# A change to a kernel

A Trainium2 kernel in raw Bass. Each change is traced through the code before it is run; then its result is given, and at the end why.

## The inputs

From the reference program:

~~~python
D_MODEL = 1024
BATCH = 1
SEQ = 256
DEPTH = 1
D_MIX = 512
N_BRANCH = 3
GLA_HEADS = 4
GLA_DK = 64
GLA_DV = 128
GLA_RANK = 16
GLA_TAU = 16.0
GLA_CHUNK = 64
POOL_WINDOWS = (2, 4, 8, 16)
POOL_GROUPS = 4
POOL_GC = D_MIX // POOL_GROUPS
MOBA_HEADS = 8
MOBA_DH = D_MIX // MOBA_HEADS
MOBA_BLOCK = 256
MOBA_TOPK = 3
MOBA_QBLOCK = 128
D_FF = -(-8 * D_MODEL // (3 * 256)) * 256
EPS = 1e-6
NEG = -1e30
IN_SIZES = (GLA_HEADS * GLA_DK, GLA_HEADS * GLA_DK, GLA_HEADS * GLA_DV, GLA_RANK,
            GLA_HEADS * GLA_DV, D_MIX, D_MIX, D_MIX, D_MIX, N_BRANCH * D_MODEL)
D_IN = sum(IN_SIZES)
D_FF_2 = 2816
HEAD_DIM = 64
NSA_HEADS = 8
NSA_KV_GROUPS = 2
NSA_HPG = NSA_HEADS // NSA_KV_GROUPS
CMP_BLOCK = 32
CMP_STRIDE = 16
CMP_HIDDEN = 256
SEL_BLOCK = 64
SEL_TOP_N = 16
SEL_Q_BLOCK = 64
WINDOW = 512
WIN_Q_BLOCK = 128
FOX_HEADS = 8
FOX_Q_BLOCK = 128
MEM_LEN = 256
MEM_HEADS = 4
MEM_HEAD_DIM = D_MODEL // MEM_HEADS
NUM_BUCKETS = 32
MAX_DISTANCE = 128
RMS_EPS = 1e-6
def setup_inputs(seed=0):
    out = dict(first_inputs(seed))
    for name, value in second_inputs(seed + 1).items():
        if name != "x":
            out[name + "_2"] = value
    return out
def setup_inputs(seed=0):
    import zlib
    import numpy as np
    out = dict(_drawn_inputs(seed))
    spreads = {}
    factors = {'gla_b_g': 2.933,
     'ffn1_norm_2': 8.0,
     'mix_norm_2': 8.0,
     'cmp_pos_k_2': 8.0,
     'cmp_pos_v_2': 3.42,
     'mem_q_norm_2': 8.0,
     'mem_kv_norm_2': 8.0,
     'ffn2_norm_2': 23.991,
     'final_norm_2': 8.378}
    for name, (base, spread) in spreads.items():
        noise = np.random.default_rng([zlib.crc32(name.encode()), seed]).standard_normal(out[name].shape)
        drawn = base * np.exp(spread * noise) if base else spread * noise
        out[name] = __import__('jax').numpy.asarray(drawn.astype(out[name].dtype))
    for name, factor in factors.items():
        out[name] = (out[name] * factor).astype(out[name].dtype)
    return out
~~~

## The kernel

This version passes the check below. Parts that the changes do not touch are left out, as marked.

~~~python
import itertools
from contextlib import ExitStack
import numpy as np
import concourse.bass as bass
from concourse import mybir
F32 = mybir.dt.float32
F32R = mybir.dt.float32r
U8 = mybir.dt.uint8
ALU = mybir.AluOpType
ACT = mybir.ActivationFunctionType
AX = mybir.AxisListType.X
NEG = -1e30
EPS = 1e-6
T = 256
D = 1024
# ... lines 16 to 21 left out
def _cols(*spans):
    return np.concatenate([np.arange(a, b) for a, b in spans])
def weight_chunks():
    out = []
    def add(name, weight, cols, rows):
        out.append((name, weight, cols, rows))
    def halves(name, weight, rows):
        for n in range(2):
            add(f"{name}{n}", weight, _cols((512 * n, 512 * n + 512)), rows)
# ... lines 31 to 56 left out
    for n in range(4):
        add(f"gg{n}", w, _cols((2848 + 512 * n, 3360 + 512 * n)), D)
    for n in range(4):
        add(f"mkv{n}", "mem_w_kv_2", _cols((512 * n, 512 * n + 512)), D)
# ... lines 61 to 67 stand in the diff
def unit_plan():
    units, chunks, at, held = [], {}, 0, []
    for name, weight, cols, rows in weight_chunks():
# ... lines 71 to 80 stand in the diff
            at += 128 * k * n
        held = []
    return units, chunks, at
MASKS = [1, 2, 4, 8, 16, 32, 64]
C_ID, C_CM, C_INV, C_ROW, C_RST = 0, 128, 512, 576, 577
C_ALL = 577 + 256
def constants():
# ... lines 88 to 103 left out
    for qb in range(2):
# ... lines 105 to 116 left out
    sel = np.zeros((8, 8, 128), f)
    for h in range(8):
        sel[h, h] = -1
# ... lines 120 to 129 left out
    def did(self, *key):
        self.n += 1
        if Signal.counting:
            self.value[key] = self.n
        assert self.value[key] == self.n, (self.sem.name, key)
        return self.sem, 1
    def at(self, *key):
        return self.sem, self.value.get(key, 0) if Signal.counting else self.value[key]
# ... lines 138 to 140 left out
    def at(self):
        return self.sem, 16 * self.times
# ... lines 143 to 145 left out
    def wait_ge(self, sem, value):
        if self.seen.get(sem.name, 0) < value:
            self.seen[sem.name] = value
            self.e.wait_ge(sem, value)
# ... lines 150 to 155 left out
class Banks:
# ... lines 157 to 161 left out
    def take(self, ring, *key):
        first, n = (0, 4) if ring == "big" else (4, 4)
        b = first + self.turn[ring] % n
        self.turn[ring] += 1
        self.uses[b] += 1
        self.where[key] = (b, self.uses[b])
        return self.tiles[b]
    def tile(self, *key):
        return self.tiles[self.where.get(key, (4, 1))[0]]
    def empty(self, *key):
        b, n = self.where[key]
        return self.sem_out[b], n - 1
    def full(self, *key):
        b, n = self.where.get(key, (4, 0))
        return self.sem_full[b], n
    def filled(self, *key):
        return self.sem_full[self.where[key][0]], 1
    def out(self, *key):
        b, n = self.where.get(key, (4, 0))
        return self.sem_out[b], n
    def emptied(self, *key):
        return self.sem_out[self.where.get(key, (4, 0))[0]], 1
class Split:
    def __init__(self, hi, lo, first, ready, second=None):
        self.hi, self.lo, self.first, self.ready, self.second = hi, lo, first, ready, second
    def of(self, f, n):
        hi, lo, first = self.second if self.second and f >= 4 else (self.hi, self.lo, self.first)
# ... lines 189 to 191 left out
    def l(self, k):
        return self.of(k, 1)[1][:, 0, :]
PRODUCTS = {"qk": ("b", "n0"), "g1": ("s", "n0"), "gv": ("a", "n0"), "gr": ("a", "n0"), "pu": ("b", "n0"),
# ... lines 195 to 201 stand in the diff
    PRODUCTS[f"gg{_n}"] = ("a", "n3")
for _n in range(2):
    for _name, _of in (("br0", "gla"), ("br1", "pool"), ("br2", "yc"), ("wo", "mixed"), ("up1", "ofox"), ("up0", "onsa"),
                       ("mo", "y"), ("co", "co"), ("f0dn", "f0"), ("f1dn", "f1"), ("f2dn", "f2")):
        PRODUCTS[f"{_name}{_n}"] = ("a", _of)
for _n in range(11):
    for _name, _of in (("f0", "n1"), ("f1", "n2"), ("f2", "n6")):
# ... lines 209 to 215 stand in the diff
    STEPS[f"first{_i}"], STEPS[f"second{_i}"] = 1, 4
for _i in range(3):
    for _n in range(11):
        STEPS[f"turn{_i}_{_n}"] = 3
THEN = {"moba": "yc", "fox": "sel", "sel": "win"}
def order(chunks, n_units):
    left, split = {}, [0]
# ... lines 223 to 226 left out
    def tick():
        for name in list(left):
            yield "step", name, 0, 0
            left[name] -= 1
            if not left[name]:
                del left[name]
                if name in THEN:
                    spawn(THEN[name])
    def drain(*names):
        names = names or tuple(left)
        while any(n in left for n in names):
            yield from tick()
    def spawn(name):
        left[name] = STEPS[name]
    def do(name):
        yield "do", name, 0, 0
    def product(name, mid={}):
        for j, u in enumerate(chunks[name]):
            yield from split_to(u + AHEAD)
            if j in mid:
                yield from mid[j]()
            yield "unit", name, j, u
            yield from tick()
        yield "end", name, 0, 0
    def at_once(name):
        def mid():
            spawn(name)
            yield from tick()
        return mid
    def ffn(i, mid={}):
# ... lines 257 to 274 stand in the diff
    yield from do("half0_1")
    yield from split_to(AHEAD)
    yield from do("squares0")
# ... lines 278 to 286 left out
    moba = False
    for n in range(6):
        yield from product(f"gt{n}")
        if not moba and "gla" not in left:
            spawn("moba")
            moba = True
    yield from drain()
    if not moba:
        spawn("moba")
        yield from drain()
    for n in range(2):
# ... lines 298 to 304 stand in the diff
    yield from do("row2")
    yield from product("f0dn0", {10: drain})
    yield from product("f0dn1")
# ... lines 308 to 311 left out
    yield from product("f1dn0", {10: drain})
    spawn("first3")
    yield from product("f1dn1")
    yield from drain()
# ... lines 316 to 323 left out
    yield from drain("memory")
# ... lines 325 to 331 left out
    yield from drain("fox")
# ... lines 333 to 336 left out
    yield from drain("cmp", "sel", "win")
    spawn("onsa")
    yield from product("up11")
    yield from product("up00")
    spawn("y_first")
# ... lines 342 to 354 stand in the diff
    spawn("end_first")
    yield from product("f2dn1")
    yield from drain()
    yield from do("end")
def build(nc, io):
    with ExitStack() as ctx:
# ... lines 361 to 367 left out
            def new(self, name, shape, dt=F32, off=None):
                size = (int(np.prod(shape[1:])) * (1 if dt == U8 else 4) + 31) // 32 * 32
                o = self.off if off is None else off
                if off is None:
                    self.off += size
                assert max(self.off, o + size) <= limit, (name, self.off - limit)
                return nc.alloc_sbuf_tensor_at(self.tag + name, shape, dt, offset=o)
# ... lines 375 to 393 left out
        ident = cst[:, C_ID:C_ID + 128]
# ... lines 395 to 418 left out
        mixed = m1.new("mixed", [128, 2, D], off=r1)
# ... lines 420 to 422 left out
        yc = m1.new("yc", [128, 2, 512], off=gqk_off)
# ... lines 424 to 436 left out
        m2 = Region("m2_", arena)
# ... lines 438 to 440 left out
        sel = m2.new("sel", [128, 8, 128])
        ckT = m2.new("ckT", [128, 8, T], off=ck_off)
        cv = m2.new("cv", [128, 2, D], off=ck_off + 8192)
# ... lines 444 to 447 left out
        w1 = [m2.new(f"w1{i}", [128, 16, 256], off=w1_off + 16384 * i) for i in range(2)]
# ... lines 449 to 457 left out
        rel = m2.new("rel", [128, 8 * 384])
# ... lines 459 to 470 left out
        onsa, ofox = m2.new("onsa", [128, 2, 512]), m2.new("ofox", [128, 2, 512])
# ... lines 472 to 478 left out
        cm = Region("cm_", arena + 16384)
        oT_hi, oT_lo = cm.new("oT_hi", [128, 8, T], F32R), cm.new("oT_lo", [128, 8, T], F32R)
# ... lines 481 to 487 stand in the diff
            if key not in small_at:
                small_at[key] = small_top[stage]
                small_top[stage] += n
                assert small_top[stage] <= (64 if stage == "all" else 392)
            return sm[:, small_at[key]:small_at[key] + n]
# ... lines 493 to 496 left out
        def spread(ap, n):
            return ap.unsqueeze(2).to_broadcast([128, ap.shape[1], n])
        banks = [ctx.enter_context(nc.psum_tensor(f"ps{i}", [128, 512], F32)) for i in range(8)]
        ps = Banks(banks, [sem(f"bank{i}_full") for i in range(8)], [sem(f"bank{i}_out") for i in range(8)])
# ... lines 501 to 508 left out
        squared, sums, root_v, root = signal("squares"), signal("sums_of_squares"), signal("root_var"), signal("root")
# ... lines 510 to 517 left out
        peak, expd, recip = signal("row_peaks"), signal("row_exponentials"), signal("row_reciprocals")
        fox_a, fox_v, nsa_v, nsa_a = (signal(n) for n in ("fox_activations", "fox_decay", "nsa_small", "nsa_gelu"))
        tbl_v, kv_v, mem_v, mem_a = (signal(n) for n in ("table_row", "kv_scaled", "mem_small", "mem_exponentials"))
# ... lines 521 to 525 left out
        units, chunks, _ = unit_plan()
# ... lines 527 to 547 left out
        for _i in range(3):
# ... lines 549 to 555 left out
        def once(work):
            def task():
                work()
                yield from ()
            return task
# ... lines 561 to 581 left out
        def run(line, unit=None, split=None, end=None, do=None, tasks=None):
# ... lines 583 to 602 left out
        def tensor(q):
# ... lines 604 to 647 left out
            def turned(tag, f0, n, src):
                for f in range(0, n, 2):
                    s = ps.take("small", "x", tag, (f0 + f) // 2)
                    q.wait_ge(*ps.empty("x", tag, (f0 + f) // 2))
                    for i in range(2):
                        for t in range(2):
                            r = e.transpose(s[:, 256 * i + 128 * t:256 * i + 128 * t + 128],
                                            src(t)[:, 128 * (f + i):128 * (f + i) + 128], ident)
                    r.then_inc(*ps.filled("x", tag, (f0 + f) // 2))
            def half(i, n):
                m = norms[i]
                turned(m.dst, 4 * n, 4, lambda t: m.src[:, t, 512 * n:512 * n + 512])
            def across(i):
# ... lines 661 to 663 left out
                q.wait_ge(*ps.empty("across", i))
                for t in range(2):
                    r = e.matmul(s[:, 128 * t:128 * t + 128], ones[:, :], diag[:, t, :], start=True, stop=True)
                r.then_inc(*ps.filled("across", i))
            def rest(i):
                yield
                yield
                yield
                across(i)
            def gla():
                s = ps.take("small", "gla_logits")
                q.wait_ge(*ps.empty("gla_logits"))
                q.wait_ge(*land["wg2"].at())
                q.wait_ge(*ps.out("g1", 0))
# ... lines 678 to 680 left out
                r.then_inc(*ps.filled("gla_logits"))
                for _ in range(5):
                    yield
                for pr in range(2):
                    for _ in range(4):
                        yield
                    for pair in range(4):
                        ss = [ps.take("small", "gla_level", 2 * pr + par, pair) for par in range(2)]
                        for par in range(2):
                            q.wait_ge(*ps.empty("gla_level", 2 * pr + par, pair))
# ... lines 691 to 933 left out
            def rel_bias():
# ... lines 935 to 947 left out
                e.matmul(s[0:8, :], tbl[0:33, :], hot[0:33, :], start=True, stop=True).then_inc(*ps.filled("table"))
                for _ in range(6):
                    yield
            def memory():
                for _ in range(6):
                    yield
                q.wait_ge(*land["mem"].at())
# ... lines 955 to 958 left out
            def gf_tokens():
                yield
                s = ps.take("small", "gf_tokens")
                q.wait_ge(*ps.empty("gf_tokens"))
                q.wait_ge(*ps.out("gf", 0))
# ... lines 964 to 1006 stand in the diff
                half(i, 0)
            def second(i):
# ... lines 1009 to 1012 left out
            def begin_half(n):
                q.wait_ge(*land["ident"].at())
# ... lines 1015 to 1017 left out
            def mixed_half(n):
                for t in range(2):
                    q.wait_ge(*gated.at("m", 2, n, t))
                turned("mixed", 4 * n, 4, lambda t: mixed[:, t, 512 * n:512 * n + 512])
# ... lines 1022 to 1025 left out
            def turn_yc():
                for qb in range(2):
                    q.wait_ge(*ps.out("moba", "values", qb))
                turned("yc", 0, 4, lambda t: yc[:, t, :])
            def turn_ofox():
                for qb in range(2):
                    q.wait_ge(*ps.out("fox", "values", qb))
                turned("ofox", 0, 4, lambda t: ofox[:, t, :])
            def turn_onsa():
                for qb in range(2):
                    q.wait_ge(*nsa_v.at("added", "win", qb))
# ... lines 1037 to 1042 left out
            run(q, unit=unit,
                do={"half0_0": lambda: begin_half(0), "half0_1": lambda: begin_half(1),
                    "rms0": lambda: rms(1), "rms1": lambda: rms(2),
# ... lines 1046 to 1053 stand in the diff
                       "first3": once(lambda: first(3)), "first5": once(lambda: first(5)), "first6": once(lambda: first(6)),
                       "second3": lambda: second(3), "second5": lambda: second(5), "second6": lambda: second(6)})
        def scalar(q):
            e = q.e
            def split(u):
# ... lines 1059 to 1062 left out
                e.activation(whi[u % NSPL][:, 0:k * n], raw[u % NRAW][:, 0:k * n], ACT.Copy).then_inc(*w_hi.did(u))
            def upper(tag, f0, n, scale=None):
                for f in range(f0, f0 + n, 2):
                    p2 = ps.tile("x", tag, f // 2)[:, :].rearrange("p (i t) -> p i t", i=2)
                    hi, _ = parts[tag].of(f, 2)
                    q.wait_ge(*ps.full("x", tag, f // 2))
                    if scale is None:
                        e.activation(hi, p2, ACT.Copy).then_inc(*x_hi.did(tag, f // 2))
                    else:
                        q.wait_ge(*land["cols"].at())
                        e.activation(hi[:, 0, :], p2[:, 0, :], ACT.Identity, scale=col(scale, f))
                        e.activation(hi[:, 1, :], p2[:, 1, :], ACT.Identity,
                                     scale=col(scale, f + 1)).then_inc(*x_hi.did(tag, f // 2))
            def half(i, n):
# ... lines 1077 to 1182 left out
                                     ps.tile(name, "turned", qb, b)[:, :].rearrange("p (i t) -> p i t", i=4),
# ... lines 1184 to 1216 left out
                    e.activation(PTs[qb][:, b:b + 4, :], ps.tile(name, "turned", qb, b)[:, :].rearrange("p (i t) -> p i t", i=4),
                                 ACT.Copy).then_inc(*ps.emptied(name, "turned", qb, b))
# ... lines 1219 to 1231 left out
            def cmp():
# ... lines 1233 to 1237 left out
                def copied(i):
                    q.wait_ge(*ps.full("gel", i))
                    e.activation(gel[i][:, :, :], ps.tile("gel", i)[:, 0:64].rearrange("p (f c) -> p f c", f=2)[:, :, 0:30],
                                 ACT.Copy).then_inc(*ps.emptied("gel", i))
# ... lines 1242 to 1249 left out
                for qb, n in enumerate((7, 15)):
                    q.wait_ge(*peak.at("cmp", qb))
                    e.activation(Pc[:, qb, :, 0:n], Pc[:, qb, :, 0:n], ACT.Exp).then_inc(*expd.did("cmp", qb))
                for _ in range(3):
                    yield
            def memory():
                for _ in range(6):
                    yield
                for n in range(2):
                    half(4, n)
                    squares(4, n)
                    yield
                for _ in range(3):
                    yield
            def gf_tokens():
                yield
# ... lines 1266 to 1289 stand in the diff
                    q.wait_ge(*x_at(i, 0, t))
                squares(i, 0)
            def second(i):
                half(i, 1)
                for t in range(2):
                    q.wait_ge(*x_at(i, 1, t))
                squares(i, 1)
                for _ in range(3):
                    yield
            def rms(i):
                half(i, 0)
                half(i, 1)
                for n in range(2):
                    for t in range(2):
                        q.wait_ge(*x_at(i, n, t))
                    squares(i, n)
            def begin():
                q.wait_ge(*ones_set.at())
                e.activation(junk[:, 0:1], ones[:, 0:1], ACT.Copy).then_inc(*warm.did())
# ... lines 1309 to 1319 left out
            def end_first():
                yield
                last_sums(0)
            def end():
                last_sums(1)
                er = small("all", 2, "end", "r")
                for t in range(2):
# ... lines 1327 to 1329 left out
                    e.activation(xe[:, t, 0:512], xrow[:, t, :], ACT.Identity,
                                 scale=er[:, t:t + 1]).then_inc(*end_a.did(t))
# ... lines 1332 to 1339 left out
            ended = {"gv": lambda: rows_out("gv", gv), "gr": out_gr, "mv": lambda: rows_out("mv", mv),
# ... lines 1341 to 1352 left out
            turns = {f"turn{i}_{c}": lambda i=i, c=c: turn(i, c) for i in range(3) for c in range(11)}
            run(q, split=split, end=ended,
                do={"begin": begin, "half0_0": lambda: half(0, 0), "half0_1": lambda: half(0, 1), "squares0": squares0,
# ... lines 1356 to 1362 stand in the diff
                       "first3": once(lambda: first(3)), "first5": once(lambda: first(5)), "first6": once(lambda: first(6)),
                       "second3": lambda: second(3), "second5": lambda: second(5), "second6": lambda: second(6), **turns})
        def vector(q):
# ... lines 1366 to 1371 left out
            def lower(tag, f0, n, scale=None):
                for f in range(f0, f0 + n, 2):
                    p2 = ps.tile("x", tag, f // 2)[:, :].rearrange("p (i t) -> p i t", i=2)
                    hi, lo = parts[tag].of(f, 2)
                    q.wait_ge(*x_hi.at(tag, f // 2))
                    if scale is None:
                        r = e.tensor_tensor(lo, p2, hi.bitcast(F32), ALU.subtract)
                    else:
                        for i in range(2):
                            r = e.scalar_tensor_tensor(
                                out=lo[:, i, :], in0=p2[:, i, :], scalar=col(scale, f + i),
                                in1=hi[:, i, :].bitcast(F32), op0=ALU.mult, op1=ALU.subtract)
                    r.then_inc(*ps.emptied("x", tag, f // 2))
            def half(i, n):
# ... lines 1386 to 1396 left out
            def norm_root(i):
# ... lines 1398 to 1400 left out
                e.tensor_tensor(m.s2, m.ss[:, 0:2], m.ss[:, 2:4], ALU.add).then_inc(*sums.did(i))
                rstd(m.r, 2, "all", i)
            def across(i):
                m = norms[i]
                q.wait_ge(*land["ident"].at())
                q.wait_ge(*root.at(i))
                if i:
                    q.wait_ge(*ps.full("across", i - 1))
# ... lines 1409 to 1411 left out
                q.wait_ge(*ps.full("across", i))
                e.tensor_copy(m.rT[:, :], ps.tile("across", i)[:, 0:T]).then_inc(*ps.emptied("across", i))
            def rest(i):
                norm_root(i)
                yield
# ... lines 1417 to 1425 stand in the diff
                    e.scalar_tensor_tensor(out=out[:, 2 * i:2 * i + 2, :], in0=p2, scalar=scale if name != "qk" or i == 1 else 1.0,
                                           in1=m.wide(), op0=ALU.mult, op1=ALU.mult).then_inc(*ps.emptied(name, i))
            def few(name, n, out):
# ... lines 1429 to 1431 left out
                e.tensor_tensor(out[0:n, :], ps.tile(name, 0)[0:n, 0:T], m.rT[0:n, :],
                                ALU.mult).then_inc(*ps.emptied(name, 0))
            def out_gr():
                for t in range(2):
# ... lines 1436 to 1438 left out
                    e.tensor_tensor(g4, g4, gnw[:, :].unsqueeze(1).to_broadcast([128, 4, 128]),
                                    ALU.mult).then_inc(*gr_v.did(t))
                e.memset(pu[:, :, 0:16], 0.0).then_inc(*pu_z.did())
            def out_pu():
                for i in range(2):
                    p2 = ps.tile("pu", i)[:, :].rearrange("p (i t) -> p i t", i=2)
# ... lines 1445 to 1620 left out
                            s = ps.tile(name, "scores", qb, g)
# ... lines 1622 to 1638 left out
                                      ps.tile(name, "turned", qb, b)[:, :].rearrange("p (i t) -> p i t", i=4)
# ... lines 1640 to 1645 left out
                    out(qb, ps.tile(name, "values", qb)[:, :].rearrange("p (h d) -> p h d", h=8), rec)
# ... lines 1647 to 1650 left out
                def out(qb, s, rec):
                    o = yc[:, qb, :].rearrange("p (h d) -> p h d", h=8)
                    e.tensor_tensor(o, s, spread(rec, 64), ALU.mult).then_inc(*ps.emptied("moba", "values", qb))
# ... lines 1654 to 1667 left out
                def out(qb, s, rec):
                    o = ofox[:, qb, :].rearrange("p (h d) -> p h d", h=8)
                    e.tensor_tensor(o, s, spread(rec, 64), ALU.mult).then_inc(*ps.emptied("fox", "values", qb))
# ... lines 1671 to 1677 left out
                        s = ps.tile(name, "scores", qb, g)
# ... lines 1679 to 1691 left out
                    e.tensor_copy(PTs[qb][:, b:b + 4, :], ps.tile(name, "turned", qb, b)[:, :].rearrange("p (i t) -> p i t", i=4)
                                  ).then_inc(*ps.emptied(name, "turned", qb, b))
# ... lines 1694 to 1696 left out
                    out(qb, ps.tile(name, "values", qb)[:, :].rearrange("p (h d) -> p h d", h=8), stat_of(name, "inverse", qb))
# ... lines 1698 to 1735 left out
                        s = ps.tile("cmp", "scores", i)[:, 64 * qb:64 * qb + 64].rearrange("p (h c) -> p h c", h=4)[:, :, 0:n]
# ... lines 1737 to 1745 left out
                    e.tensor_tensor(P, P, spread(mx, n), ALU.subtract).then_inc(*peak.did("cmp", qb))
# ... lines 1747 to 1764 left out
                                      ps.tile("cmp", "turned", qb, i)[0:n, :].rearrange("p (h t) -> p h t", h=4)
# ... lines 1766 to 1771 left out
                                    ps.tile("cmp", "values", qb)[:, :].rearrange("p (h d) -> p h d", h=8), spread(cc, 64),
# ... lines 1773 to 1781 left out
                def out(qb, s, rec):
                    cc = stat_of(name, "gate", qb)
                    o = onsa[:, qb, :].rearrange("p (h d) -> p h d", h=8)
                    e.tensor_tensor(cc, rec, gf[:, qb, 16 + 8 * w:24 + 8 * w], ALU.mult).then_inc(*nsa_v.did("gate", name, qb))
                    q.wait_ge(*nsa_v.at("gate", name, qb))
                    if w or qb:
                        q.wait_ge(*(nsa_v.at("added", name, 0) if qb else nsa_v.at("added", "sel", 1)))
                    e.tensor_tensor(otmp[:, :, :], s, spread(cc, 64), ALU.mult).then_inc(*ps.emptied(name, "values", qb))
                    q.wait_ge(*ps.out(name, "values", qb))
                    q.wait_ge(*(nsa_v.at("added", "sel", qb) if w else ps.out("cmp", "values", qb)))
                    e.tensor_tensor(o, o, otmp[:, :, :], ALU.add).then_inc(*nsa_v.did("added", name, qb))
# ... lines 1793 to 1802 left out
            def memory():
# ... lines 1804 to 1809 left out
            def out_kv():
                for i in range(2):
                    s = ps.tile("kv", i)
                    p2 = s[:, :].rearrange("p (i t) -> p i t", i=2)
                    q.wait_ge(*used.at(ends["kv"]))
                    q.wait_ge(*ps.out("across", 3))
                    e.tensor_tensor(p2, p2, norms[3].wide(), ALU.mult).then_inc(*kv_v.did(i))
# ... lines 1817 to 1826 left out
                    r.then_inc(*ps.emptied("kv", i))
            def out_ksw():
                p2 = ps.tile("ksw", 0)[:, :].rearrange("p (i t) -> p i t", i=2)
# ... lines 1830 to 1860 stand in the diff
                half(i, 1)
                yield from rest(i)
            def begin():
# ... lines 1864 to 1867 left out
            def end_first():
                yield
                for t in range(2):
                    q.wait_ge(*x_at(7, 0, t))
                    q.wait_ge(*land["row3"].at())
                    e.tensor_tensor(xrow[:, t, :], x[:, t, 0:512], row[:, 0:512], ALU.mult).then_inc(*end_v.did("first", t))
            def end():
                es, e2, er = (small("all", n, "end", w) for n, w in ((4, "ss"), (2, "s2"), (2, "r")))
                for n in range(2):
                    q.wait_ge(*squared.at("end", n, 1))
                e.tensor_tensor(e2, es[:, 0:2], es[:, 2:4], ALU.add).then_inc(*sums.did("end"))
# ... lines 1879 to 1881 left out
                for t in range(2):
                    e.scalar_tensor_tensor(out=xe[:, t, 512:1024], in0=x[:, t, 512:1024], scalar=er[:, t:t + 1],
                                           in1=row[:, 512:1024], op0=ALU.mult, op1=ALU.mult).then_inc(*end_v.did("second", t))
            ended = {"qk": lambda: kept("qk", gqk, 0.125), "g1": lambda: few("g1", 16, g1T), "gr": out_gr, "pu": out_pu,
# ... lines 1886 to 1888 left out
            for n in range(2):
# ... lines 1890 to 1896 left out
                ended[f"f1dn{n}"] = lambda n=n: out_sum(3, f"f1dn{n}", n, 0.5)
                ended[f"mo{n}"] = lambda n=n: out_sum(5, f"mo{n}", n, 1.0)
# ... lines 1899 to 1905 stand in the diff
            turns = {f"turn{i}_{c}": lambda i=i, c=c: turn(i, c) for i in range(3) for c in range(11)}
            run(q, split=split, end=ended,
                do={"begin": begin, "half0_0": lambda: half(0, 0), "half0_1": lambda: half(0, 1),
# ... lines 1909 to 1915 stand in the diff
                       "first6": once(lambda: first(6)), "second3": lambda: second(3), "second5": lambda: second(5),
                       "second6": lambda: second(6), **turns})
        def gpsimd(q):
            e = q.e
            def power(y, total, n, mean, stage, *key):
                v = small(stage, n, "rstd", "v", *key)
                e.tensor_scalar(v, total, mean, EPS, ALU.mult, ALU.add).then_inc(*root_v.did("var", *key))
                q.wait_ge(*root_v.at("var", *key))
                q.wait_ge(*expo_set.at())
                e.tensor_tensor(y, v, expo[:, 0:n], ALU.pow).then_inc(*root_v.did("power", *key))
            def rest(i):
                q.wait_ge(*sums.at(i))
                power(norms[i].r, norms[i].s2, 2, 1.0 / D, "all", i)
                for _ in range(3):
                    yield
            def rms(i):
                q.wait_ge(*sums.at("rms", i))
                power(small("all", 2, "rms", i, "r"), small("all", 2, "rms", i, "s2"), 2, 1.0 / D, "all", "rms", i)
            def second(i):
                yield from rest(i)
            def memory():
# ... lines 1937 to 1939 left out
            def gla():
# ... lines 1941 to 2086 left out
    units, chunks, total = unit_plan()
# ... lines 2088 to 2117 left out
~~~

## The check

Each version is built for the chip and then run in the instruction-level simulator with its race detector on. The run must end, and the outputs must be finite and agree with the reference within bounds. A version can fail by a data race, a semaphore race, a deadlock, NaN or inf, wrong values, a read of memory that it has not written, or a refusal by the build. The simulator fills memory that was never written with NaN and refuses most reads of bytes that still belong to an earlier tile.

## Change 1, to the kernel above

~~~diff
--- before.py
+++ after.py
@@ -61,7 +61,8 @@
     halves("up1", "w_up_fox_2", 512)
     halves("up0", "w_up_nsa_2", 512)
     halves("mo", "mix_w_out_2", D)
-    halves("cq", "mem_w_q_2", D)
+    for h in range(4):
+        add(f"cq{h}", "mem_w_q_2", _cols((256 * h, 256 * h + 256)), D)
     halves("co", "mem_w_o_2", D)
     ffn("f2", "ffn2_w_gate_2", "ffn2_w_up_2", "ffn2_w_down_2")
     return out
@@ -71,10 +72,11 @@
         n = len(cols) * (2 if isinstance(weight, tuple) else 1)
         kt = min(rows // 128, max(1, UNIT // n))
         held.append([(name, k0, min(kt, rows // 128 - k0), n) for k0 in range(0, rows // 128, kt)])
-        if name in ("wo0", "mo0", "co0"):
+        if name in ("wo0", "mo0", "cq0", "co0"):
             continue
         if len(held) == 2:
-            held = [a[i:i + 2] for i in (0, 2) for a in held]
+            half = len(held[0]) // 2
+            held = [a[i:i + half] for i in (0, half) for a in held]
         for name, k0, k, n in itertools.chain(*held):
             chunks.setdefault(name, []).append(len(units))
             units.append((at, k, n, k0))
@@ -195,7 +197,7 @@
             "mq": ("b", "n0"), "mk": ("b", "n0"), "mv": ("a", "n0"), "qf": ("b", "n3"), "kf": ("b", "n3"),
             "vf": ("a", "n3"), "gf": ("s", "n3"), "kv": ("b", "n3"), "qn": ("b", "n3"), "ksw": ("b", "n3"),
             "vsw": ("a", "n3"), "mkv0": ("b", "n4"), "mkv1": ("b", "n4"), "mkv2": ("a", "n4"), "mkv3": ("a", "n4"),
-            "cq0": ("b", "n5"), "cq1": ("b", "n5")}
+            **{f"cq{h}": ("b", "n5") for h in range(4)}}
 for _n in range(6):
     PRODUCTS[f"gt{_n}"] = ("a", "n0")
 for _n in range(4):
@@ -209,7 +211,7 @@
         PRODUCTS[f"{_name}gu{_n}"] = ("b", _of)
 NORMS = ("norm_mix_pre", "norm_ffn_pre", "ffn1_norm_2", "mix_norm_2", "mem_kv_norm_2", "mem_q_norm_2", "ffn2_norm_2")
 STEPS = {"gla": 25, "pool": 5, "moba": 15, "fox": 13, "cmp": 9, "sel": 8, "win": 8, "mixed_first": 1, "mixed_second": 1, "yc": 1, "onsa": 1, "rel": 8, "memory": 12, "w1": 17,
-         "gf_tokens": 2, "y_first": 1, "y_second": 1, "mem0": 4, "mem1": 4, "end_first": 2}
+         "gf_tokens": 2, "y_first": 1, "y_second": 1, **{f"mem{h}": 4 for h in range(4)}, "end_first": 2}
 for _i in range(7):
     STEPS[f"rest{_i}"] = 4
 for _i in (3, 5, 6):
@@ -257,18 +259,19 @@
         for c in range(11):
             yield from product(f"f{i}gu{c}", mid if c == 0 else {})
             spawn(f"turn{i}_{c}")
-    def woven(name, then):
-        halves = [f"{name}0", f"{name}1"]
-        for j, n in ((j, n) for first in (0, 2) for n in halves for j in (first, first + 1)):
-            u = chunks[n][j]
+    def woven(halves, mid={}, then={}):
+        n = len(chunks[halves[0]]) // 2
+        for i, (name, j) in enumerate((name, j) for first in (0, n) for name in halves for j in range(first, first + n)):
+            u = chunks[name][j]
             yield from split_to(u + AHEAD)
-            yield "unit", n, j, u
+            if i in mid:
+                yield from mid[i]()
+            yield "unit", name, j, u
+            if j == 2 * n - 1:
+                yield "end", name, 0, 0
             yield from tick()
-            if j == 3:
-                yield "end", n, 0, 0
-                if n == halves[0] and then:
-                    spawn(then)
-        yield from drain()
+            if j == 2 * n - 1 and name in then:
+                spawn(then[name])
     yield from do("begin")
     yield from do("half0_0")
     yield from split_to(0)
@@ -298,7 +301,8 @@
         for i in range(3):
             yield from product(f"br{i}{n}")
         spawn(("mixed_first", "mixed_second")[n])
-    yield from woven("wo", None)
+    yield from woven(("wo0", "wo1"))
+    yield from drain()
     yield from do("rms0")
     spawn("rest1")
     yield from ffn(0)
@@ -342,13 +346,14 @@
     yield from product("up01")
     yield from drain()
     spawn("y_second")
-    yield from woven("mo", "first5")
-    yield from product("cq0", {1: at_once("second5")})
-    spawn("mem0")
-    yield from product("cq1")
-    spawn("mem1")
-    yield from tick()
-    yield from woven("co", "first6")
+    yield from woven(("mo0", "mo1"), then={"mo0": "first5"})
+    yield from drain()
+    yield from woven(("cq0", "cq1"), {1: at_once("second5")}, {"cq0": "mem0", "cq1": "mem1"})
+    for h in (2, 3):
+        yield from product(f"cq{h}")
+        spawn(f"mem{h}")
+    yield from woven(("co0", "co1"), then={"co0": "first6"})
+    yield from drain()
     yield from do("row3")
     yield from ffn(2, {1: at_once("second6")})
     yield from product("f2dn0", {10: drain})
@@ -481,7 +486,7 @@
         cm.off += 8192
         cqT = cm.new("cqT", [128, 8, T])
         cP = cm.new("cP", [128, 2, 4, T])
-        cPT = cm.new("cPT", [128, 2, 8, 128])
+        cPT = cm.new("cPT", [128, 4, 4, 128])
         co = cm.new("co", [128, 2, D])
         small_at, small_top = {}, {"all": 0, "m1": 64, "m2": 64}
         def small(stage, n, *key):
@@ -964,43 +969,36 @@
                 for t in range(2):
                     r = e.transpose(s[:, 32 * t:32 * t + 32], gfT[0:32, 128 * t:128 * t + 128], ident[0:32, 0:32])
                 r.then_inc(*ps.filled("gf_tokens"))
-            def mem_heads(g):
+            def mem_head(h):
+                s = ps.take("small", "mem", "scores", h)
+                q.wait_ge(*ps.empty("mem", "scores", h))
+                q.wait_ge(*ps.out(f"cq{h}", 0))
+                q.wait_ge(*ps.out("mkv1", 1))
                 for qb in range(2):
-                    s = ps.take("small", "mem", "scores", g, qb)
-                    q.wait_ge(*ps.empty("mem", "scores", g, qb))
-                    q.wait_ge(*ps.out(f"cq{g}", 1))
-                    q.wait_ge(*ps.out("mkv1", 1))
-                    for i in range(2):
-                        for k in range(2):
-                            f = 2 * (2 * g + i) + k
-                            r = e.matmul(s[:, 256 * i:256 * i + 256], cqT[:, f, 128 * qb:128 * qb + 128], ckT[:, f, :],
-                                         start=k == 0, stop=k == 1)
-                    r.then_inc(*ps.filled("mem", "scores", g, qb))
-                yield
+                    for f in range(2 * h, 2 * h + 2):
+                        r = e.matmul(s[:, 256 * qb:256 * qb + 256], cqT[:, f, 128 * qb:128 * qb + 128], ckT[:, f, :],
+                                     start=f == 2 * h, stop=f > 2 * h)
+                r.then_inc(*ps.filled("mem", "scores", h))
+                yield
+                s = ps.take("small", "mem", "turned", h)
+                q.wait_ge(*ps.empty("mem", "turned", h))
+                q.wait_ge(*mem_a.at("exp", h))
+                for i in range(4):
+                    r = e.transpose(s[:, 128 * i:128 * i + 128], cP[:, i // 2, h, 128 * (i % 2):128 * (i % 2) + 128], ident)
+                r.then_inc(*ps.filled("mem", "turned", h))
+                yield
+                s = ps.take("small", "mem", "values", h)
+                q.wait_ge(*ps.empty("mem", "values", h))
+                q.wait_ge(*ps.out("mem", "turned", h))
+                q.wait_ge(*ps.out("mkv3", 1))
                 for qb in range(2):
-                    s = ps.take("small", "mem", "turned", g, qb)
-                    q.wait_ge(*ps.empty("mem", "turned", g, qb))
-                    q.wait_ge(*mem_a.at("exp", g, qb))
-                    for i in range(4):
-                        r = e.transpose(s[:, 128 * i:128 * i + 128],
-                                        cP[:, qb, 2 * g + i // 2, 128 * (i % 2):128 * (i % 2) + 128], ident)
-                    r.then_inc(*ps.filled("mem", "turned", g, qb))
-                yield
-                for qb in range(2):
-                    s = ps.take("small", "mem", "values", g, qb)
-                    q.wait_ge(*ps.empty("mem", "values", g, qb))
-                    q.wait_ge(*ps.out("mem", "turned", g, qb))
-                    q.wait_ge(*ps.out("mkv3", 1))
-                    for i in range(2):
-                        h = 2 * g + i
-                        for k in range(2):
-                            r = e.matmul(s[:, 256 * i:256 * i + 256], cPT[:, qb, 2 * h + k, :],
-                                         cv[:, k, 256 * h:256 * h + 256], start=k == 0, stop=k == 1)
-                    r.then_inc(*ps.filled("mem", "values", g, qb))
-                yield
-                for qb in range(2):
-                    q.wait_ge(*ps.out("mem", "values", g, qb))
-                turned("co", 4 * g, 4, lambda t: co[:, t, 512 * g:512 * g + 512])
+                    for k in range(2):
+                        r = e.matmul(s[:, 256 * qb:256 * qb + 256], cPT[:, h, 2 * qb + k, :],
+                                     cv[:, k, 256 * h:256 * h + 256], start=k == 0, stop=k == 1)
+                r.then_inc(*ps.filled("mem", "values", h))
+                yield
+                q.wait_ge(*ps.out("mem", "values", h))
+                turned("co", 2 * h, 2, lambda t: co[:, t, 256 * h:256 * h + 256])
             def first(i):
                 for t in range(2):
                     q.wait_ge(*x_at(i, 0, t))
@@ -1046,8 +1044,8 @@
                     "ofox": turn_ofox},
                 tasks={"gla": gla, "pool": pool, "moba": moba, "fox": fox, "cmp": cmp, "sel": lambda: selected(0, "sel"),
                        "win": lambda: selected(1, "win"), "rel": rel_bias,
-                       "memory": memory, "gf_tokens": gf_tokens, "mem0": lambda: mem_heads(0),
-                       "mem1": lambda: mem_heads(1), "mixed_first": once(lambda: mixed_half(0)),
+                       "memory": memory, "gf_tokens": gf_tokens, **{f"mem{h}": lambda h=h: mem_head(h) for h in range(4)},
+                       "mixed_first": once(lambda: mixed_half(0)),
                        "mixed_second": once(lambda: mixed_half(1)), "yc": once(turn_yc), "onsa": once(turn_onsa),
                        "y_first": once(lambda: y_half(0)), "y_second": once(lambda: y_half(1)),
                        "rest0": lambda: rest(0), "rest1": lambda: rest(1), "rest2": lambda: rest(2),
@@ -1266,24 +1264,20 @@
                 q.wait_ge(*ps.full("gf_tokens"))
                 e.activation(gf[:, :, :], ps.tile("gf_tokens")[:, 0:64].rearrange("p (t c) -> p t c", t=2),
                              ACT.Sigmoid).then_inc(*ps.emptied("gf_tokens"))
-            def mem_heads(g):
+            def mem_head(h):
+                s, mx, total = ps.tile("mem", "scores", h), small("m2", 2, "mem", "peak", h), small("m2", 2, "mem", "sums", h)
+                q.wait_ge(*mem_v.at("peak", h))
                 for qb in range(2):
-                    s = ps.tile("mem", "scores", g, qb)
-                    p2 = s[:, :].rearrange("p (i t) -> p i t", i=2)
-                    mx, total = small("m2", 2, "mem", "peak", g, qb), small("m2", 2, "mem", "sums", g, qb)
-                    q.wait_ge(*mem_v.at("peak", g, qb))
-                    for i in range(2):
-                        r = e.activation(cP[:, qb, 2 * g + i, :], p2[:, i, :], ACT.Exp, bias=mx[:, i:i + 1],
-                                         accum_out=total[:, i:i + 1])
-                    r.then_inc(*mem_a.did("exp", g, qb))
-                yield
-                q.wait_ge(*ps.full("mem", "turned", g, 1))
-                e.activation(cPT[:, 1, 4 * g:4 * g + 4, :],
-                             ps.tile("mem", "turned", g, 1)[:, :].rearrange("p (i t) -> p i t", i=4),
-                             ACT.Copy).then_inc(*ps.emptied("mem", "turned", g, 1))
-                yield
-                yield
-                upper("co", 4 * g, 4)
+                    r = e.activation(cP[:, qb, h, :], s[:, 256 * qb:256 * qb + 256], ACT.Exp, bias=mx[:, qb:qb + 1],
+                                     accum_out=total[:, qb:qb + 1])
+                r.then_inc(*mem_a.did("exp", h))
+                yield
+                q.wait_ge(*ps.full("mem", "turned", h))
+                e.activation(cPT[:, h, :, :], ps.tile("mem", "turned", h)[:, :].rearrange("p (i t) -> p i t", i=4),
+                             ACT.Copy).then_inc(*ps.emptied("mem", "turned", h))
+                yield
+                yield
+                upper("co", 2 * h, 2)
             def first(i):
                 half(i, 0)
                 for t in range(2):
@@ -1356,7 +1350,7 @@
                     "rms0": lambda: rms(1), "rms1": lambda: rms(2), "ofox": lambda: upper("ofox", 0, 4),
                     "end": end},
                 tasks={"gla": gla, "pool": pool, "moba": moba, "fox": fox, "cmp": cmp, "sel": lambda: together("sel"), "win": lambda: together("win"), "memory": memory,
-                       "gf_tokens": gf_tokens, "mem0": lambda: mem_heads(0), "mem1": lambda: mem_heads(1),
+                       "gf_tokens": gf_tokens, **{f"mem{h}": lambda h=h: mem_head(h) for h in range(4)},
                        "mixed_first": once(lambda: upper("mixed", 0, 4)), "mixed_second": once(lambda: upper("mixed", 4, 4)),
                        "yc": once(lambda: upper("yc", 0, 4)), "onsa": once(lambda: upper("onsa", 0, 4)),
                        "y_first": once(lambda: upper("y", 0, 4)), "y_second": once(lambda: upper("y", 4, 4)), "end_first": end_first,
@@ -1417,9 +1411,9 @@
                 yield
                 yield
                 across(i)
-            def kept(name, out, scale=1.0):
+            def kept(name, out, scale=1.0, n=2):
                 m = norm_of(name)
-                for i in range(2):
+                for i in range(n):
                     p2 = ps.tile(name, i)[:, :].rearrange("p (i t) -> p i t", i=2)
                     q.wait_ge(*used.at(ends[name]))
                     q.wait_ge(*ps.out("across", m.i))
@@ -1830,31 +1824,24 @@
                 q.wait_ge(*used.at(ends["ksw"]))
                 q.wait_ge(*ps.out("across", 3))
                 e.tensor_tensor(ksw[:, :, :], p2, norms[3].wide(), ALU.mult).then_inc(*ps.emptied("ksw", 0))
-            def mem_heads(g):
-                for qb in range(2):
-                    p2 = ps.tile("mem", "scores", g, qb)[:, :].rearrange("p (i t) -> p i t", i=2)
-                    mx, total, rec = (small("m2", 2, "mem", w, g, qb) for w in ("peak", "sums", "inverse"))
-                    q.wait_ge(*ps.full("mem", "scores", g, qb))
-                    e.tensor_reduce(mx, p2, AX, ALU.max).then_inc(*mem_v.did("max", g, qb))
-                    q.wait_ge(*mem_v.at("max", g, qb))
-                    e.tensor_scalar(mx, mx, -1.0, None, ALU.mult).then_inc(*mem_v.did("peak", g, qb))
-                    q.wait_ge(*mem_a.at("exp", g, qb))
-                    e.reciprocal(rec, total).then_inc(*ps.emptied("mem", "scores", g, qb))
-                yield
-                q.wait_ge(*ps.full("mem", "turned", g, 0))
-                e.tensor_copy(cPT[:, 0, 4 * g:4 * g + 4, :],
-                              ps.tile("mem", "turned", g, 0)[:, :].rearrange("p (i t) -> p i t", i=4)
-                              ).then_inc(*ps.emptied("mem", "turned", g, 0))
-                yield
-                for qb in range(2):
-                    rec = small("m2", 2, "mem", "inverse", g, qb)
-                    o = co[:, qb, 512 * g:512 * g + 512].rearrange("p (i d) -> p i d", i=2)
-                    q.wait_ge(*ps.full("mem", "values", g, qb))
-                    q.wait_ge(*ps.out("mem", "scores", g, qb))
-                    e.tensor_tensor(o, ps.tile("mem", "values", g, qb)[:, :].rearrange("p (i d) -> p i d", i=2),
-                                    spread(rec, 256), ALU.mult).then_inc(*ps.emptied("mem", "values", g, qb))
-                yield
-                lower("co", 4 * g, 4)
+            def mem_head(h):
+                mx, total, rec = (small("m2", 2, "mem", w, h) for w in ("peak", "sums", "inverse"))
+                q.wait_ge(*ps.full("mem", "scores", h))
+                e.tensor_reduce(mx, ps.tile("mem", "scores", h)[:, :].rearrange("p (i t) -> p i t", i=2), AX,
+                                ALU.max).then_inc(*mem_v.did("max", h))
+                q.wait_ge(*mem_v.at("max", h))
+                e.tensor_scalar(mx, mx, -1.0, None, ALU.mult).then_inc(*mem_v.did("peak", h))
+                yield
+                q.wait_ge(*mem_a.at("exp", h))
+                e.reciprocal(rec, total).then_inc(*ps.emptied("mem", "scores", h))
+                yield
+                q.wait_ge(*ps.full("mem", "values", h))
+                q.wait_ge(*ps.out("mem", "scores", h))
+                e.tensor_tensor(co[:, :, 256 * h:256 * h + 256],
+                                ps.tile("mem", "values", h)[:, :].rearrange("p (i d) -> p i d", i=2),
+                                spread(rec, 256), ALU.mult).then_inc(*ps.emptied("mem", "values", h))
+                yield
+                lower("co", 2 * h, 2)
             def first(i):
                 half(i, 0)
             def second(i):
@@ -1899,7 +1886,8 @@
                 ended[f"co{n}"] = lambda n=n: out_sum(6, f"co{n}", n, 1.0)
                 ended[f"f2dn{n}"] = lambda n=n: out_sum(7, f"f2dn{n}", n, 0.5)
                 ended[f"mkv{n}"] = lambda n=n: kept(f"mkv{n}", ckT[:, 4 * n:4 * n + 4, :])
-                ended[f"cq{n}"] = lambda n=n: kept(f"cq{n}", cqT[:, 4 * n:4 * n + 4, :], 1.0 / 16)
+            for h in range(4):
+                ended[f"cq{h}"] = lambda h=h: kept(f"cq{h}", cqT[:, 2 * h:2 * h + 2, :], 1.0 / 16, 1)
             for i in range(3):
                 for c in range(11):
                     ended[f"f{i}gu{c}"] = lambda i=i, c=c: out_gu(i, c)
@@ -1909,7 +1897,7 @@
                     "rms0": lambda: rms(0), "rms1": lambda: rms(1), "ofox": lambda: lower("ofox", 0, 4),
                     "mixer2": mixer2, "end": end},
                 tasks={"gla": gla, "pool": pool, "moba": moba, "fox": fox, "cmp": cmp, "sel": lambda: selected(0, "sel"), "win": lambda: selected(1, "win"), "rel": rel_bias, "memory": memory,
-                       "mem0": lambda: mem_heads(0), "mem1": lambda: mem_heads(1), "mixed_first": once(lambda: lower("mixed", 0, 4)), "mixed_second": once(lambda: lower("mixed", 4, 4)),
+                       **{f"mem{h}": lambda h=h: mem_head(h) for h in range(4)}, "mixed_first": once(lambda: lower("mixed", 0, 4)), "mixed_second": once(lambda: lower("mixed", 4, 4)),
                        "yc": once(lambda: lower("yc", 0, 4)), "onsa": once(lambda: lower("onsa", 0, 4)),
                        "y_first": once(lambda: lower("y", 0, 4)), "y_second": once(lambda: lower("y", 4, 4)), "end_first": end_first, "rest0": lambda: rest(0), "rest1": lambda: rest(1),
                        "rest2": lambda: rest(2), "first3": once(lambda: first(3)), "first5": once(lambda: first(5)),
~~~

### Trace

1. Inventory, in diff order.
 - `weight_chunks`: `cq0/cq1` of 512 columns become `cq0..cq3` of 256 columns.
 - `unit_plan`: `cq0` is now held with `cq1`; the interleave length is `half` instead of 2.
 - `PRODUCTS`, `STEPS`: four `cq`, four `mem` entries of 4 steps.
 - `woven`: takes a tuple, `mid`, `then`; "end" now comes before the tick; the drain moves to the callers.
 - `order`: `wo`, `mo`, `co` use the new form; `cq0/cq1` are woven with `second5` spawned at i=1; `cq2`, `cq3` are plain products.
 - `cPT`: [128,2,8,128] becomes [128,4,4,128].
 - `mem_head(h)` on tensor, scalar, vector: small-ring banks keyed per head; signals `mem_a`, `mem_v`.
 - `kept`: new `n=2`; `ended["cq{h}"]` passes n=1.

2. Chunk sizes. `UNIT` is left out, but the old `woven` indexed exactly four chunks of `wo0` (1024 rows, 512 columns), so kt=2 and UNIT lies in 1024..1535. For 256 columns kt is 4 or 5, giving two chunks either way. `half` is 1 for `cq` and 2 for `wo`, `mo`, `co`. The units are emitted cq0/0, cq1/0, cq0/1, cq1/1. `woven` has n = 2//2 = 1 and visits (cq0,0), (cq1,0), (cq0,1), (cq1,1). The orders agree.

3. Does `cPT` keep its layout across engines? The transposes i=0..3 read `cP[:, i // 2, h, 128*(i % 2)...]`, so slot i is qb=i//2, key block k=i%2. Scalar copies all four to `cPT[:, h, :, :]`. The values matmul reads `cPT[:, h, 2*qb + k, :]` against `cv[:, k, 256h...]`. Slot 3 is qb 1, k 1 on both sides. Size stays 2048 floats per partition. The indices close.

4. PSUM groups in `mem_head`. Scores: qb=0 runs f=2h with start and 2h+1 with stop, then qb=1 opens in columns 256..511. The Trainium skill's PSUM page says a starting matmul clears bits over the bank, not data; the qb=0 group is already complete, so nothing is lost. Values have the same shape.

5. Can the scores bank be freed while scalar reads it? Vector waits `mem_a.at("exp", h)` before the reciprocal that carries `ps.emptied("mem","scores",h)`, and scalar attaches that signal to its second `Exp`. The bank outlives both reads. Before the multiply, vector waits `ps.out("mem","scores",h)`, covering `rec` on its own queue. The turned bank is emptied by the scalar copy, and tensor waits `ps.out("mem","turned",h)` before values.

6. Small columns: before, three names by g by qb at 2 each, 24; now three names by four heads at 2 each, 24. No growth.

7. Step counts of `mem_head`: tensor, scalar and vector each have three yields, so four parts, matching `STEPS` 4. Vector's parts are max/peak, reciprocal, multiply, `lower`; scalar's are exp, copy, nothing, `upper`.

8. Ticks through the cq section, starting with `left` empty after the drain:
 - i=0: unit cq0/0, tick does nothing.
 - i=1: `mid` spawns `second5` and ticks (step 1), unit cq1/0, tick (step 2).
 - i=2: unit cq0/1; j=1 equals 2n-1, so "end cq0" is yielded here; then tick (step 3); spawn `mem0`.
 - i=3: unit cq1/1, "end cq1", tick (`second5` step 4, `mem0` step 1); spawn `mem1`.

9. What does vector do at "end cq0"? `ended["cq0"]` is `kept("cq0", cqT[:, 0:2, :], 1.0/16, 1)`. `PRODUCTS` gives it `n5`, and `kept` issues `q.wait_ge(*ps.out("across", m.i))` and multiplies by `m.wide()`, the row scale of norm 5. Who raises `ps.out("across", 5)`? Only vector's `across(5)`: `e.tensor_copy(m.rT[:, :], ...).then_inc(*ps.emptied("across", i))`.

10. When does vector issue it? `second(i)` is `half(i, 1)` then `yield from rest(i)`; `rest` is `norm_root(i)`, three yields, then `across(i)`. So `across(5)` belongs to step 4. By step 8 only two steps have run at "end cq0", and step 4 follows "end cq1". Vector's own stream has the wait before the instruction that satisfies it.

11. Could the wait be vacuous? `ps.out` returns the bank's `sem_out` and the use number n assigned when tensor took the bank; the (4,0) default serves keys not yet placed. Value n requires the release of this very use, which is the later `tensor_copy`. `seen` skips only values already awaited, and that release cannot have been awaited. Nor can another engine supply it: tensor waits `ps.empty` (n-1) before reusing a bank, and its `across(5)` is also in step 4. Tensor's fill alone does not raise `sem_out`.

12. Does `run` perform "end" in line order? Its body is left out. The previous schedule fits in-line ends: `cq0` had four chunks with `second5` spawned before j=1, so ticks after mid, j=1, j=2 and j=3 made four steps, and "end" followed. `ffn(2, {1: at_once("second6")})` with four chunks in `f2gu0` has the same count. Nothing printed defers an end.

13. Would the order inside `woven` alone account for it? With the tick ahead of the end there would be three steps at cq0's end, still short of four. The two-chunk weave and the moved end both contribute.

14. The remaining sites. At `co`: `mem0` ends at cq3's first tick, `mem1` at its second, `mem2` after co0/1 and `mem3` after co1/1. co0/0 and co0/1 need features 0..3, present; co0/2 and co0/3 need 4..7, present. For `mo0` the pre-end tick has no live task. `wo` still drains afterwards.

15. Weighing. The new head code is consistent in layout, banks and steps. The schedule makes vector wait on `ps.out("across", 5)` ahead of its own `across(5)`, on every interleaving of the engines. Tensor then starves on `ps.out("cq0", 0)` and the rest follows. No earlier fault was found in the printed lines. The forecast is a hang; the residual doubt is the unprinted `run`.

Verdict before the run: it deadlocks (chance of passing: 5 in 100).

### Result

The version deadlocked.

~~~text
DeadlockException: Deadlock detected!
simulate(): machine quiescent with 60 timeline(s) still parked — deadlock:
  core 0 I-10846: parked on SemWait { wait: SyncWait { sync_type: semaphore, id: 131, ant_name: Some("root_diagonal"), wait_mode: sem_ge_imm, wait_value: Some(6), wait_reg: None }, receive_overhead_ns: 29 }
  core 0 I-12657: parked on SemWait { wait: SyncWait { sync_type: semaphore, id: 127, ant_name: Some("sums_of_squares"), wait_mode: sem_ge_imm, wait_value: Some(9), wait_reg: None }, receive_overhead_ns: 35 }
[cut]
~~~

## Trying a fix

Steps 8 to 10 found this fault. The wait for `root_diagonal` at 6 is likely tensor's `across(5)`, starved of vector's diagonal; `sums_of_squares` at 9 is likely norm 6, downstream. The message is cut. A repair must finish `second5` before "end cq0".

~~~diff
--- before.py
+++ after.py
@@ -349,5 +349,5 @@
     yield from woven(("mo0", "mo1"), then={"mo0": "first5"})
     yield from drain()
-    yield from woven(("cq0", "cq1"), {1: at_once("second5")}, {"cq0": "mem0", "cq1": "mem1"})
+    yield from woven(("cq0", "cq1"), {1: at_once("second5"), 2: drain}, {"cq0": "mem0", "cq1": "mem1"})
     for h in (2, 3):
         yield from product(f"cq{h}")
~~~

Steps 1 and 2 of `second5` stay around unit cq1/0; `drain` at i=2 adds steps 3 and 4, so vector issues `across(5)` before `kept("cq0", ...)`. `left` is then empty and the `mem` ticks keep their places. The small ring's four banks close by count. The risk is what the hang hid: with four heads, `co` is written while cq3 still reads norm 5, and whether their storage overlaps stands in left-out lines. A pass is likely. Chance of passing: 83 in 100.

The patched version passed the check.

The pass confirms the cure: `drain` issues `across(5)` before "end cq0". The run (the patched version was not run on a chip) does not prove the matching of both semaphores to lines, a guess at left-out lines. Given up is the chance to put a unit between steps 2 and 3, or between steps 3 and 4, of `second5`. Another mend, which was not run, is to spawn it at i=0 and tick before "end", which gives four steps.

## Why change 1 failed

One engine's stream cannot pass a wait whose increment it issues later. The Trainium skill's PSUM page calls the Vector queue strict FIFO, so a chip would hang too. Before the change, four chunks of `cq0` left room for all of `second5` ahead of its "end".

The trace in hindsight. The forecast of a deadlock was right, and steps 8 to 10 decided it.

Step 15 is false in "Tensor then starves on `ps.out("cq0", 0)`". `second5` was spawned before `mem0`, so at i=3's tick Tensor meets `across(5)` first and likely parks there on Vector's diagonal, never reaching the wait in `mem_head(0)`.

Step 13 holds: moving the tick ahead of "end" would still leave three steps of four. The patched version leaves that order alone and drains before unit cq0/1. Step 12 left open whether the unprinted `run` defers an end; the deadlock supports in-line ends.

To carry over. When a change alters how many ticks come before a product's "end", as a cut into fewer chunks or a later spawn of a task does, count the task steps taken before that "end" and compare them with the step that releases what the end handler waits for on the same engine. Include whether the end stands before or after the tick.
